# A change to a kernel

A Trainium2 kernel in raw Bass. Each change is traced through the code before it is run; then its result is given, and at the end why.

## The inputs

From the reference program:

~~~python
D_MODEL = 1024
BATCH = 1
SEQ = 256
DEPTH = 2
MEM_LEN = 256
HEAD_DIM = 64
SELF_WIDTH = 3 * D_MODEL // 4
N_MOBA_HEADS = SELF_WIDTH // HEAD_DIM
N_DIFF_HEADS = SELF_WIDTH // (2 * HEAD_DIM)
N_MEM_HEADS = 4
MEM_WIDTH = N_MEM_HEADS * HEAD_DIM
A_IN = 3 * SELF_WIDTH + MEM_WIDTH
B_IN = SELF_WIDTH + MEM_WIDTH
D_FF = 4 * D_MODEL
MOBA_BLOCK = 256
MOBA_TOPK = 3
Q_BLOCK = 128
MOBA_Q_CHUNK = 32
ROPE_THETA = 10000.0
EPS = 1e-6
NEG = -1e30
N_A_LAYERS = DEPTH // 2
N_B_LAYERS = DEPTH - N_A_LAYERS
N_HEADS = 16
HEAD_DIM_2 = D_MODEL // N_HEADS
D_FF_2 = ((8 * D_MODEL // 3 + 127) // 128) * 128
CONV_WIDTH = 3
CHUNK = 64
N_A_LAYERS_2 = DEPTH // 2
N_B_LAYERS_2 = DEPTH - N_A_LAYERS_2
RMS_EPS = 1e-6
FORGET_BIAS = 3.0
_drawn_inputs = setup_inputs
def setup_inputs(seed=0):
    out = dict(first_inputs(seed))
    for name, value in second_inputs(seed + 1).items():
        if name != "x":
            out[name + "_2"] = value
    return out
def setup_inputs(seed=0):
    import zlib
    import numpy as np
    out = dict(_drawn_inputs(seed))
    spreads = {}
    factors = {'a_lambda': 4.633,
     'a_subln': 2.685,
     'a_mem_norm': 8.0,
     'kv_norm': 6.894,
     'b_norm_attn': 8.0,
     'b_mem_norm': 8.0,
     'b_norm_mlp': 3.401,
     'fox_pre_g_2': 2.785}
    for name, (base, spread) in spreads.items():
        noise = np.random.default_rng([zlib.crc32(name.encode()), seed]).standard_normal(out[name].shape)
        drawn = base * np.exp(spread * noise) if base else spread * noise
        out[name] = __import__('jax').numpy.asarray(drawn.astype(out[name].dtype))
    for name, factor in factors.items():
        out[name] = (out[name] * factor).astype(out[name].dtype)
    return out
~~~

## The kernel

This version passes the check below. Parts that the changes do not touch are left out, as marked.

~~~python
import math
from contextlib import ExitStack
import numpy as np
import concourse.bass as bass
from concourse import mybir
P = 128
D = 1024
TOK = 256
KT = D // P
HEAD = 64
SELF_W = 3 * D // 4
MEM_W = D - SELF_W
# ... lines 13 to 30 left out
TOKEN_K = {"out_sb": KT, "down_sb": D_FF2 // P, "out_fox": KT, "down_fox": D_FF2 // P}
TOKEN_WIDTH = D // 2
def token_units(name):
    k_tiles = range(0, TOKEN_K[name], 2)
# ... lines 35 to 38 left out
    plan, unit, tile = {}, 0, 0
# ... lines 40 to 42 left out
        plan[name] = dict(name=name, tiles=tiles, ks=ks, unit=unit, tile=tile, body=body, trips=tiles // body,
                          units=TOKEN_K.get(name, tiles * len(ks)), values=values)
# ... lines 45 to 47 left out
def value_units(name):
    units, first = [], 0
    for group, width in enumerate(VALUE_GROUPS[name]):
        per = D // width
# ... lines 52 to 59 left out
    plan, n, t, tiles, plain = {}, 0, 0, 0, 0
# ... lines 61 to 73 left out
        plan[name] = rows
    return plan
def build_program(nc, ins, out):
    f32, f32r = mybir.dt.float32, mybir.dt.float32r
    ALU, ACT, AX = mybir.AluOpType, mybir.ActivationFunctionType, mybir.AxisListType
    plan, heads = stream_plan(), attention_plan()
# ... lines 80 to 82 left out
    with ctx:
        def sb(name, shape, dt=f32):
            return ctx.enter_context(nc.sbuf_tensor(name, shape, dt))
        def sem(name):
            return ctx.enter_context(nc.semaphore(name))
        raw = sb("raw", [P, RING, KT * P])
        w_hi = sb("w_hi", [P, RING, KT * P], f32r)
        w_lo = sb("w_lo", [P, RING, KT * P], f32r)
        X = sb("X", [P, KT, TOK])
# ... lines 92 to 99 stand in the diff
        wf_hi = sb("wf_hi", [P, KT, P], f32r)
        wf_lo = sb("wf_lo", [P, KT, P], f32r)
        token_cols = sb("token_cols", [P, 16])
        sb("lead_ident", [P, 32])
# ... lines 104 to 124 left out
        log_ms = sb("log_ms", [P, TOK])
        rstd = sb("rstd", [P, TOK])
# ... lines 127 to 131 left out
        with ExitStack() as mlp:
# ... lines 133 to 136 left out
            prod = mlp_sb("prod", [P, 2, TOK])
        a_hi, a_lo = a[:, 0], a[:, 1]
# ... lines 139 to 144 left out
        u_buf = H[:, 0:4, :]
        m_buf = H[:, 4:6, :]
        gate = H[:, 6:8, :]
# ... lines 148 to 150 left out
        Z = sb("Z", [P, 16, TOK])
# ... lines 152 to 165 left out
        bank = [ctx.enter_context(nc.psum_tensor(f"bank{b}", [P, 2 * TOK], f32)) for b in range(8)]
# ... lines 167 to 179 left out
        units_done = sem("units_done")
        tile_out = sem("tile_out")
# ... lines 182 to 184 left out
        rstd_ready = sem("rstd_ready")
# ... lines 186 to 217 left out
        prod_ready = sem("prod_ready")
        a_hi_ready = sem("a_hi_ready")
# ... lines 220 to 238 left out
        xr_done = sem("xr_done")
        xr_out = sem("xr_out")
        gain_in = sem("gain_in")
# ... lines 242 to 247 stand in the diff
        y_first_ready = sem("y_first_ready")
        y_rstd = sem("y_rstd")
        x_new = sem("x_new")
# ... lines 251 to 254 left out
        OPERANDS = {"mem_a": (0, 1), "in_a": (8, 1), "mem_b": (16, 1), "up_a": (24, 1), "in_b": (32, 2),
                    "q_b": (33, 2), "up_b": (48, 1), "in_sb": (56, 1), "up_sb": (64, 1), "in_fox": (72, 2),
                    "q_fox": (73, 2), "up_fox": (88, 1)}
        GAIN_OF = {"mem_a": "a_mem_norm", "mem_b": "b_mem_norm", "in_a": "a_norm_attn", "up_a": "a_norm_mlp",
# ... lines 259 to 261 left out
        NORMS = {n: i for i, n in enumerate(
            ["in_a", "mem_a", "up_a", "in_b", "up_b", "in_sb", "final", "up_sb",
             "in_fox", "up_fox"])}
        MS_AFTER = {"in_a": 3, "up_a": 1, "in_b": 2, "up_b": 1, "in_sb": 3, "up_sb": 1, "in_fox": 3,
# ... lines 266 to 282 left out
        def operand_count(name, i, per, k):
            first, step = OPERANDS[name]
            return i * (per * step) + (first + step * k + 1)
# ... lines 286 to 292 stand in the diff
                          (0, 1): 3 if name.startswith("out") else 2, (1, 1): 4} for name in TOKEN_K}
        X_NEW = ((1, 2, 3, 6), (4, 5, 7, 8))
        MEMORY_K, LAST_K = (SELF_W // P, SELF_W // P + 1), SELF_W // P - 1
# ... lines 296 to 308 left out
        def in_turns(x):
            return x.rearrange("p (h a) -> p a h", h=2)
        def halves_of(x):
            return x.rearrange("p (h a) -> p h a", h=2)
        def product(b):
            return bank[b][:, 0:TOK].rearrange("p (a h) -> p h a", h=2)
        def conv_u(b):
            return bank[4 + b % 2][:, 0:TOK]
        def high_and_low(x, k):
            return x[:, :, k, :].rearrange("p s (h a) -> p s a h", h=2)
        def low_product(b):
            return bank[b][:, TOK:2 * TOK].rearrange("p (a h) -> p h a", h=2)
# ... lines 321 to 365 left out
        def _(sp):
# ... lines 367 to 379 left out
            def load(g, f, part, free, slot):
                at, k = sum(g["ks"][:part]), g["ks"][part]
# ... lines 382 to 384 left out
            def rotate(name, j):
# ... lines 386 to 389 left out
                at = 2 * (pair % 2)
# ... lines 391 to 394 left out
            def forget_rows(j):
# ... lines 396 to 400 left out
                at = 2 * (j % 2)
# ... lines 402 to 408 left out
            for name in order:
                g = plan[name]
                nk, body = len(g["ks"]), g["body"]
# ... lines 412 to 447 left out
            for piece in range(4):
                tt, half = piece // 2, piece % 2
                part = slice(half * TOKEN_WIDTH, (half + 1) * TOKEN_WIDTH)
# ... lines 451 to 454 left out
        def _(pe):
# ... lines 456 to 548 left out
            def token_gemm(name, src_hi, src_lo, operand_tile, start=0, stop=None):
# ... lines 550 to 562 left out
                for s, (group, k0) in list(enumerate(units))[start:stop]:
# ... lines 564 to 596 left out
                    last.then_inc(units_done, 1)
            def out_part(name, s, k_tiles):
                g = plan[name]
                slot, dst = (g["unit"] + s) % RING, bank[OUT_BANK[s]][:, 0:TOK]
                for k in k_tiles:
                    if k == MEMORY_K[0]:
                        pe.wait_ge(lo_ready, g["unit"] + s + 1)
                        if OUT_BANK[s] < 2:
                            pe.wait_ge(tile_out, g["tile"] + s - 1)
# ... lines 606 to 612 left out
                    if k == LAST_K:
                        last.then_inc(units_done, 1)
            def out_tiles(name, parts):
# ... lines 616 to 618 left out
                for s in range(RING, g["tiles"]):
                    slot, dst = (g["unit"] + s) % RING, bank[OUT_BANK[s % RING]][:, 0:TOK]
                    pe.wait_ge(lo_ready, g["unit"] + s + 1)
                    pe.wait_ge(tile_out, g["tile"] + s - RING + 1)
                    for k in range(KT):
                        w = slice(k * P, (k + 1) * P)
                        nc.tensor.matmul(dst, w_hi[:, slot, w], in_turns(o_hi[:, k, :]), start=k == 0, stop=False)
                        nc.tensor.matmul(dst, w_hi[:, slot, w], in_turns(o_lo[:, k, :]), start=False, stop=False)
                        last = nc.tensor.matmul(dst, w_lo[:, slot, w], in_turns(o_hi[:, k, :]), start=False, stop=k == KT - 1)
                    last.then_inc(units_done, 1)
            def gemm(name, src_hi, src_lo, operand_tile=None):
# ... lines 630 to 636 stand in the diff
                            pe.wait_ge(first_lo, s + 1)
                        else:
                            pe.wait_ge(lo_ready, i * (body * nk) + (g["unit"] + s + 1))
                        if part == 0 and g["tile"]:
                            pe.wait_ge(tile_out, i * body + (g["tile"] + s // nk - banks + 1))
                        at, slot, k_tiles = sum(g["ks"][:part]), (g["unit"] + s) % RING, g["ks"][part]
                        if name in DOWN_OF:
                            pe.wait_ge(a_ready, RING + PRODUCTS[DOWN_OF[name]] + at + k_tiles)
                        for k in range(k_tiles):
                            w = slice(k * P, (k + 1) * P)
                            begin, end = part == 0 and k == 0, part == nk - 1 and k == k_tiles - 1
                            dst = bank[b][:, 0:TOK]
                            if name == "mem_a" and s < 2 and k == KT // 2:
                                pe.wait_ge(lo_ready, s + 1)
                            if s == 0 and operand_tile is not None:
# ... lines 652 to 659 stand in the diff
                                                        start=False, stop=False)
                                if not begin:
                                    last = nc.tensor.matmul(both, w_hi[:, slot, w], pair, start=False, stop=end)
                                continue
                            nc.tensor.matmul(dst, w_hi[:, slot, w], in_turns(src_hi[:, at + k, :]), start=begin, stop=False)
                            nc.tensor.matmul(dst, w_hi[:, slot, w], in_turns(src_lo[:, at + k, :]), start=False, stop=False)
                            last = nc.tensor.matmul(dst, w_lo[:, slot, w], in_turns(src_hi[:, at + k, :]), start=False,
                                                    stop=end)
                        last.then_inc(units_done, 1)
                        if first and s == MS_AFTER.get(name):
                            mean_square()
                def together():
                    units = MS_AFTER[name] + 1
                    first_rows(name)
                    for k in range(KT):
                        pe.wait_ge(h_hi, operand_count(name, 0, 0, k))
                        w = slice(k * P, (k + 1) * P)
                        for s in range(units):
                            if k == 0:
                                pe.wait_ge(lo_ready, g["unit"] + s + 1)
                                pe.wait_ge(tile_out, g["tile"] + s - banks + 1)
# ... lines 681 to 684 left out
                        for s in range(units):
# ... lines 686 to 688 left out
                            if k == KT - 1:
                                last.then_inc(units_done, 1)
# ... lines 691 to 693 left out
                    pe.wait_ge(tile_out, g["tile"] + units - banks + 1)
                    keep_warm(ones, 1)
                    trip(0, done=units)
                peeled = name in OPERANDS
                if name in TOGETHER:
                    together()
# ... lines 700 to 707 stand in the diff
                    pe.wait_ge(x_mean_ready, TOKEN_NORMS.index(norm) + 1)
                    pe.wait_ge(rstd_ready, n_ms[0])
                    for tt in range(2):
# ... lines 711 to 717 left out
                if n_ms[0]:
                    pe.wait_ge(rstd_ready, n_ms[0])
# ... lines 720 to 904 left out
        def run_projection(eng, name, lead, split, before=None, after=None, middle=None, opening=()):
            g = plan[name]
            nk, body = len(g["ks"]), g["body"]
            per = body * nk
            at = order.index(name)
            following = plan[order[at + 1]] if at + 1 < len(order) else None
            def trip(i, first, last):
                held = []
                start = 0
                if first and name in TOGETHER:
                    for what, s in opening:
                        if what == "split":
                            split(i, per, g["unit"] + s + lead, g["ks"][0])
                        elif what == "middle":
                            middle[s]()
                        else:
                            {"before": before, "after": after}[what](i, g["unit"] + s + 1, s, first)
# ... lines 922 to 928 stand in the diff
                    if not last or ahead < per:
                        split(i, per, g["unit"] + ahead, g["ks"][ahead % nk])
                    elif following is not None:
                        split(i, per, g["unit"] + ahead, following["ks"][(ahead - per) % len(following["ks"])])
                    if holds:
# ... lines 934 to 939 stand in the diff
                        for tile in held:
                            for work in (before, after):
                                if work is not None:
                                    work(*tile)
            peel = name in MS_AFTER
            if peel and g["trips"] > 1:
                trip(0, True, False)
# ... lines 947 to 955 left out
        def _(act):
            steps, n_norm, n_vt, n_columns, early = [0], [0], [0], [0], set()
            def link(instruction):
                steps[0] += 1
                instruction.then_inc(act_step, 1)
                act.wait_ge(act_step, steps[0])
            def split(i, per_trip, unit, k):
# ... lines 963 to 967 left out
                if unit >= RING:
                    act.wait_ge(units_done, i * per_trip + (unit - RING + 1))
                nc.scalar.copy(w_hi[:, slot, 0:k * P], raw[:, slot, 0:k * P]).then_inc(hi_ready, 1)
            def high(name, src, dst, i, per, k):
                nc.scalar.activation(dst[:, i * per + k, :], src[:, i * per + k, :], ACT.Identity,
                                     scale=gain(GAIN_OF[name], i * per + k)).then_inc(h_hi, 1)
# ... lines 974 to 989 left out
            def stream_tile(name, operands, norm, behind=None):
                per = plan[name]["body"]
                def tile(i, done, b, first):
                    act.wait_ge(tile_out, i * per + (plan[name]["tile"] + b + 1))
                    for operand, dst in operands:
                        high(operand, X, dst, i, per, b)
                    at = i * (per * TOK) + b * TOK
                    if norm == "in_sb":
                        x = X[:].rearrange("p k t -> p (k t)")[:, bass.ds(at, TOK)]
                        both_squared(x, joint_root[:, bass.ds(i * per + b, 1)], i, 2 * per, 2 * b)
                        if behind is not None and (i, b) == behind[:2]:
                            behind[2]()
                        return
                    squared(norm, X[:].rearrange("p k t -> p (k t)")[:, bass.ds(at, TOK)], i, per, b)
                return tile
            def token_stage(name, entry=()):
# ... lines 1006 to 1008 left out
                def output_squared(group, tt):
# ... lines 1010 to 1014 left out
                    nc.scalar.activation(junk, bank[TOKEN_BANK[group, tt]][:, 0:TOKEN_WIDTH], ACT.Square,
                                         scale=D ** -0.5,
                                         accum_out=y_part[:, group, tt:tt + 1]).then_inc(y_squared, 1)
                def output_scale(tt):
# ... lines 1019 to 1022 left out
                    nc.scalar.activation(y_scale[:, tt:tt + 1], y_log[:, tt:tt + 1], ACT.Exp,
                                         scale=-0.5).then_inc(y_rstd, 1)
# ... lines 1025 to 1042 left out
            def new_operands(t, operands):
                junk = square[:].rearrange("p b c -> p (b c)")
                for k in range(KT):
                    act.wait_ge(xt_done, KT * t + k + 1)
                    for operand, dst in operands:
                        nc.scalar.activation(dst[:, k, :], transposed_x(k), ACT.Identity,
                                             scale=gain(GAIN_OF[operand], k)).then_inc(h_hi, 1)
# ... lines 1050 to 1062 left out
            def out_projection(name, operand):
                g = plan[name]
                for s in range(g["tiles"]):
                    if s < RING:
                        split(0, RING, g["unit"] + s + RING, KT)
                    act.wait_ge(tile_out, g["tile"] + s + 1)
                    high(operand, X, h2_hi, 0, 0, s)
                    squared(operand, X[:, s, :], 0, 0, s)
                    if s >= RING:
# ... lines 1072 to 1081 stand in the diff
                nc.scalar.copy(a_hi[:, i * 2 + pair, :], prod[:, pair % 2, :]).then_inc(a_hi_ready, 1)
            def conv_gelu(name):
                base, tap0, first_tile = PRODUCTS[name], FIRST_TAP[name], plan[name]["tile"]
                layer = 0 if name == "up_sb" else 1
                def tile(i, done, b, first):
                    pair = b // 2
                    act.wait_ge(tile_out, i * 4 + (first_tile + b + 1))
                    act.wait_ge(prod_ready, i * 2 + (base + pair - 1))
                    nc.scalar.activation(c_buf2[:, b, :], conv_u(b), ACT.Identity,
                                         scale=conv[:, layer, 2, bass.ds(i * 4 + b, 1)],
                                         bias=conv[:, layer, 3, bass.ds(i * 4 + b, 1)]).then_inc(tap2_ready, 1)
                    if not (first and b < 2):
                        act.wait_ge(taps_done, i * 4 + (tap0 + b - 1))
                    nc.scalar.activation(m_buf[:, b % 2, :], conv_u(b), ACT.Identity,
                                         scale=conv[:, layer, 0, bass.ds(i * 4 + b, 1)]).then_inc(m_ready, 1)
                    if b % 2:
                        act.wait_ge(taps_done, i * 4 + (tap0 + b))
                        nc.scalar.activation(gate[:, pair, :], c_buf2[:, b - 1, :],
                                             ACT.Gelu_apprx_tanh).then_inc(gelu_ready, 1)
                        if not (first and b == 1):
                            conv_high(name, i, b - 1)
                return tile
            def project(name, before=None, after=None, middle=None):
                run_projection(act, name, RING, split, before, after, middle,
                               [("middle", 0), ("split", 0), ("middle", 1), ("after", 0), ("split", 1),
                                ("after", 1)])
            def norm_scale(columns=False):
                act.wait_ge(ms_done, n_norm[0] + 1)
                token = list(NORMS)[n_norm[0]] in TOKEN_NORMS
                scale = 1.0 if token else 1.0 / D
                eps = joint_eps if n_norm[0] == NORMS["in_sb"] else eps_col[:]
                dst = rstd_mem if n_norm[0] in (NORMS["mem_a"], NORMS["final"]) else rstd
                src = bank[6 if n_norm[0] == NORMS["final"] else 7][:, 0:TOK]
                if columns:
                    act.wait_ge(v_out, VALUE_PIECES * n_columns[0])
                    n_columns[0] += 1
                    link(nc.scalar.activation(log_ms_col[:], x_mean if token else bank[7][:, TOK:TOK + 2], ACT.Ln,
                                              scale=scale, bias=eps))
                    nc.scalar.activation(rstd_col[:], log_ms_col[:], ACT.Exp, scale=-0.5).then_inc(col_ready, 1)
# ... lines 1121 to 1127 stand in the diff
            def load_exp():
                nc.scalar.preload_act_table_set("natural_log_exp_and_others")
            def load_gate():
                act.wait_ge(prod_ready, PRODUCTS["up_b"] + D_FF // P)
# ... lines 1132 to 1140 left out
            def memory_squares(tiles):
                for k in tiles:
                    nc.scalar.activation(mem_square[:, k, :], ZM[:, k, :], ACT.Square).then_inc(sq_done, 1)
            def lambda_exponentials():
                act.wait_ge(lam_ready, 1)
                nc.scalar.activation(lam_exp[:], lam_sum[:], ACT.Exp).then_inc(lam_ready, 1)
            def values(name, middle=None):
                g = plan[name]
                units = value_units(name)
                for s, (group, first, width, k_tiles) in enumerate(units):
# ... lines 1151 to 1163 left out
                    if k_tiles.stop == KT:
                        act.wait_ge(units_done, g["unit"] + s + 1)
                        act.wait_ge(col_ready, n_columns[0])
                        for tt in range(2):
                            nc.scalar.activation(v_tok[:, tt, first:first + width],
                                                 bank[2 * group + tt][:, 0:width], ACT.Identity,
                                                 scale=rstd_col[:, tt:tt + 1]).then_inc(v_out, 1)
# ... lines 1171 to 1187 left out
            def attention(name):
# ... lines 1189 to 1238 left out
                def sub_scale(u):
# ... lines 1240 to 1243 left out
                    link(nc.scalar.activation(log_ms[:], bank[2][:, j % 2 * TOK:(j % 2 + 1) * TOK], ACT.Ln,
                                              scale=1.0 / (2 * HEAD), bias=eps_col[:]))
# ... lines 1246 to 1276 left out
            nc.scalar.copy(w_hi[:, 0, FIRST], raw[:, 0, FIRST]).then_inc(first_hi, 1)
# ... lines 1278 to 1282 left out
            nc.scalar.copy(w_hi[:, 0, FIRST.stop:], raw[:, 0, FIRST.stop:]).then_inc(hi_ready, 1)
# ... lines 1284 to 1287 left out
            nc.scalar.copy(w_hi[:, 1, FIRST], raw[:, 1, FIRST]).then_inc(first_hi, 1)
            nc.scalar.copy(w_hi[:, 1, FIRST.stop:], raw[:, 1, FIRST.stop:]).then_inc(hi_ready, 1)
# ... lines 1290 to 1301 left out
            for u in range(1, RING):
                for k in (2 * u - 2, 2 * u - 1):
                    squared("in_a", X[:, k, :], 0, 0, k)
                split(0, RING, RING + u, KT)
            for k in (6, 7):
                squared("in_a", X[:, k, :], 0, 0, k)
            values("in_a")
            fused("in_a", lambda s: query_key_tile("in_a", s), attention("in_a"), 3,
# ... lines 1310 to 1322 stand in the diff
            values("in_sb")
            fused("in_sb", lambda s: query_key_tile("in_sb", s), attention("in_sb"), 3,
                  {(0, 0): lambda: residual_half(1),
                   (10, 1): lambda: split_early(plan["out_sb"]["unit"] + RING)})
            token_stage("out_sb")
            new_operands(0, [("up_sb", h2_hi)])
            project("up_sb", after=conv_gelu("up_sb"), middle=(norm_scale, load_gelu))
            token_stage("down_sb", {0: lambda: conv_high("up_sb", plan["up_sb"]["trips"], 0), 1: load_exp})
            new_operands(1, [("in_fox", h1_hi), ("q_fox", h2_hi)])
# ... lines 1332 to 1343 left out
        def _(dve):
            steps, early = [0], set()
            def link(instruction):
                steps[0] += 1
                instruction.then_inc(dve_step, 1)
                dve.wait_ge(dve_step, steps[0])
            def split(i, per_trip, unit, k):
# ... lines 1351 to 1355 left out
                nc.vector.tensor_tensor(w_lo[:, slot, 0:k * P], raw[:, slot, 0:k * P],
                                        w_hi[:, slot, 0:k * P].bitcast(f32), ALU.subtract).then_inc(lo_ready, 1)
# ... lines 1358 to 1361 left out
            def evict(name, s):
# ... lines 1363 to 1366 left out
                dst, scale = (Z[:, s, :] if s < 16 else None), rstd
                memory = s - (g["tiles"] - g["values"])
                if memory >= 0:
                    dst, scale = ZM[:, 4 + memory, :], rstd_mem
# ... lines 1371 to 1392 left out
            def second_half(u):
                dve.wait_ge(hi_ready, u + 1)
                nc.vector.tensor_tensor(w_lo[:, u, FIRST.stop:], raw[:, u, FIRST.stop:],
                                        w_hi[:, u, FIRST.stop:].bitcast(f32), ALU.subtract).then_inc(lo_ready, 1)
            def memory_sums():
                total = mem_square[:, KT // 2, :]
                dve.wait_ge(sq_done, KT * NORMS["mem_a"] + KT)
                for k in range(KT // 2 + 1, KT - 1):
                    link(nc.vector.tensor_tensor(total, total, mem_square[:, k, :], ALU.add))
                nc.vector.tensor_tensor(total, total, mem_square[:, KT - 1, :], ALU.add).then_inc(mem_added, 1)
            def scale_memory():
                dve.wait_ge(rstd_ready, NORMS["mem_a"] + 1)
                dve.wait_ge(h_lo, operand_count("mem_b", 0, 0, KT - 1))
                dve.wait_ge(sum_done, 2 * KT)
                for u in range(RING):
                    nc.vector.tensor_tensor(ZM[:, u, :], Z[:, 8 + u, :], rstd_mem[:],
                                            ALU.mult).then_inc(mem_scaled, 1)
            def take_memory(u):
                dve.wait_ge(units_done, u + 1)
                nc.vector.tensor_copy(halves_of(Z[:, 8 + u, :]), product(u)).then_inc(tile_out, 1)
            def low(name, src, dst_hi, dst_lo, i, per, k):
                at = i * per + k
                dve.wait_ge(h_hi, operand_count(name, i, per, k))
                nc.vector.scalar_tensor_tensor(dst_lo[:, at, :], src[:, at, :], gain(GAIN_OF[name], at),
                                               dst_hi[:, at, :].bitcast(f32), ALU.mult,
                                               ALU.subtract).then_inc(h_lo, 1)
# ... lines 1419 to 1429 stand in the diff
                        behind[2]()
                return tile
            def out_projection(name, operand):
                g = plan[name]
                for s in range(g["tiles"]):
                    dve.wait_ge(units_done, g["unit"] + s + 1)
                    x = halves_of(X[:, s, :])
                    nc.vector.tensor_tensor(x, product(OUT_BANK[s % RING]), x, ALU.add).then_inc(tile_out, 1)
# ... lines 1438 to 1441 left out
                low(operand, X, h2_hi, h2_lo, 0, 0, g["tiles"] - 1)
                split(0, RING, g["unit"] + g["tiles"] + RING - 2, KT)
            def split_product(i, per, m, slot, dst):
                dve.wait_ge(prod_ready, i * per + (m + 1))
                dve.wait_ge(a_hi_ready, i * per + (m + 1))
                nc.vector.tensor_tensor(a_lo[:, dst, :], prod[:, slot, :], a_hi[:, dst, :].bitcast(f32),
                                        ALU.subtract).then_inc(a_ready, 1)
            def relu(name):
# ... lines 1450 to 1462 stand in the diff
            def conv_taps(name):
                tap0, first_tile = FIRST_TAP[name], plan[name]["tile"]
                layer = 0 if name == "up_sb" else 1
                def before(i, done, b, first):
                    dve.wait_ge(units_done, done)
                    dve.wait_ge(rstd_ready, NORMS[name] + 1)
# ... lines 1469 to 1471 left out
                    nc.vector.tensor_tensor(halves_of(conv_u(b)), product(b), halves_of(rstd[:]),
                                            ALU.mult).then_inc(tile_out, 1)
                def after(i, done, b, first):
                    dve.wait_ge(m_ready, i * 4 + (tap0 + b + 1))
                    dve.wait_ge(tap2_ready, i * 4 + (tap0 + b + 1))
                    dve.wait_ge(tile_out, i * 4 + (first_tile + b + 1))
                    nc.vector.scalar_tensor_tensor(c_buf2[:, b, 1:TOK], conv_u(b)[:, 0:TOK - 1],
                                                   conv[:, layer, 1, bass.ds(i * 4 + b, 1)],
                                                   c_buf2[:, b, 1:TOK], ALU.mult, ALU.add).then_inc(tap1_ready, 1)
# ... lines 1481 to 1483 left out
            def project(name, before=None, after=None):
                run_projection(dve, name, RING - 1, split, before, after, None,
                               [("split", 0), ("before", 0), ("before", 1), ("split", 1), ("after", 0),
                                ("after", 1)])
            def join_gains():
                final, pre = (gains[:, GAINS.index(name), :] for name in ("final_norm", "sb_pre_g_2"))
                nc.vector.memset(joint_eps, EPS * EPS)
                nc.vector.tensor_tensor(joint_root, final, final, ALU.mult).then_inc(gain_squared, 1)
                nc.vector.tensor_tensor(joint_gain, final, pre, ALU.mult).then_inc(gain_joined, 1)
                dve.wait_ge(gain_joined, 1)
            def final_rows(tiles):
                dve.wait_ge(rstd_ready, NORMS["final"] + 1)
# ... lines 1496 to 1498 left out
            def token_stage(name, operands=(), entry=()):
# ... lines 1500 to 1502 left out
                def output(group, tt):
                    if tt == 0 and group == 0:
                        dve.wait_ge(gain_in, 32 if t < 2 else 64)
                    part = slice(group * TOKEN_WIDTH, (group + 1) * TOKEN_WIDTH)
# ... lines 1507 to 1509 left out
                def update(tt, first, width):
                    part = slice(first, first + width)
# ... lines 1512 to 1578 left out
            def attention(name):
# ... lines 1580 to 1614 left out
                def normalised(u):
# ... lines 1616 to 1623 left out
                    for qt, cols in enumerate(query_tiles(u)):
                        p = p_buf[:, n % 4, cols]
                        if second:
                            last = nc.vector.scalar_tensor_tensor(p, p, rcp[:, qt:qt + 1],
# ... lines 1628 to 1727 left out
            def lambda_sums():
                dve.wait_ge(consts_in, 16 * len(CONSTS))
                nc.vector.tensor_scalar(subln_s[:], subln[:], 1.0 - LAM_INIT, None, ALU.mult)
                for pair in range(2):
                    last = nc.vector.tensor_tensor(lam_prod[:, pair, :], lam_in[:, 2 * pair, :],
                                                   lam_in[:, 2 * pair + 1, :], ALU.mult)
                link(last)
                nc.vector.tensor_reduce(lam_sum[:], lam_prod[:], AX.X, ALU.add).then_inc(lam_ready, 1)
            def lambda_difference():
                dve.wait_ge(lam_ready, 2)
                link(nc.vector.tensor_tensor(neg_lam[:], lam_exp[:, 1:2], lam_exp[:, 0:1], ALU.subtract))
                nc.vector.tensor_scalar(neg_lam[:], neg_lam[:], -LAM_INIT, None, ALU.add).then_inc(lam_ready, 1)
                dve.wait_ge(lam_ready, 3)
            values("in_a", {1: lambda: memory_lows(0), 3: memory_sums, 4: lambda: memory_lows(KT // 2)})
            dve.wait_ge(tile_out, RING)
            fused("in_a", lambda s: query_key_tile("in_a", s), attention("in_a"), 3,
# ... lines 1744 to 1749 stand in the diff
                  {(9, 0): lambda: split_early("out_b")})
# ... lines 1751 to 1756 stand in the diff
            fused("in_sb", lambda s: query_key_tile("in_sb", s), attention("in_sb"), 3,
                  {(8, 0): lambda: split(0, RING, plan["out_sb"]["unit"] + RING - 2, KT),
                   (10, 0): lambda: split_early("out_sb"), (11, 0): lambda: split_early("out_sb", RING)})
            token_stage("out_sb", [("up_sb", h2_hi, h2_lo)])
            project("up_sb", *conv_taps("up_sb"))
            token_stage("down_sb", [("in_fox", h1_hi, h1_lo), ("q_fox", h2_hi, h2_lo)],
                        {0: lambda: conv_low("up_sb", plan["up_sb"]["trips"], 0)})
            values("in_fox")
            dve.wait_ge(f_logits, 1)
            dve.wait_ge(rstd_ready, NORMS["in_fox"] + 1)
            link(nc.vector.tensor_tensor(halves_of(f_x), product(6), halves_of(rstd[:]), ALU.mult))
            link(nc.vector.tensor_scalar(f_x, f_x, b_f[:], -1.0, ALU.add, ALU.mult))
            nc.vector.scalar_tensor_tensor(f_n, f_x, -1.0, f_x, ALU.mult, ALU.min).then_inc(f_abs, 1)
# ... lines 1770 to 1772 left out
            nc.vector.tensor_scalar(f_x, f_sum, 1.0 / SCALE, None, ALU.mult).then_inc(f_cum, 1)
# ... lines 1774 to 1778 left out
        def _(pool):
            steps, n_odd = [0], [0]
            def link(instruction):
                steps[0] += 1
                instruction.then_inc(pool_step, 1)
                pool.wait_ge(pool_step, steps[0])
            def sum_squares(norm):
# ... lines 1786 to 1789 left out
                def add(i, b, first):
# ... lines 1791 to 1801 left out
            def memory_sums():
# ... lines 1803 to 1808 left out
                nc.gpsimd.tensor_tensor(rstd_mem[:], rstd_mem[:], mem_square[:, 3, :],
                                        ALU.add).then_inc(sum_done, KT)
            def sum_both():
# ... lines 1812 to 1815 left out
                with pool.Fori(0, KT) as i:
                    for b, total in enumerate((sumsq, rstd_mem)):
                        pool.wait_ge(sq_done, i * 2 + (KT * n + b + 1))
                        pool.wait_ge(sum_done, i * 2 + (KT * n + b))
                        nc.gpsimd.tensor_tensor(total[:], total[:], square[:, b, :], ALU.add).then_inc(sum_done, 1)
            def rope(layer):
                for j in range(ROPE_PAIRS):
                    pair = ROPE_PAIRS * layer + j
                    z = Z[:, 2 + 2 * j:4 + 2 * j, :]
                    pool.wait_ge(tile_out, plan[("in_a", "in_b")[layer]]["tile"] + 2 * j + 4)
                    if pair:
                        pool.wait_ge(roped, pair)
                    nc.gpsimd.tensor_tensor(turned, z, rope_c[:].unsqueeze(1).broadcast_to([P, 2, TOK]),
                                            ALU.mult).then_inc(cos_done, 1)
            def stick_weights():
                for u in heads["stick"][:SUMMED]:
# ... lines 1832 to 1835 left out
                    nc.gpsimd.tensor_tensor(c, c, s_buf[:, n % 4, 0:whole], ALU.add).then_inc(arg_ready, 1)
            def forget_masks():
                for u in heads["forget"]:
                    n, j = u["n"], u["j"]
                    kept = forget_buf[:, n % 4, :].rearrange("p (a c) -> p a c", c=P)
                    pool.wait_ge(f_row_in[j % 2], 16 * (j // 2 + 1))
                    nc.gpsimd.tensor_tensor(kept[:, 2:4, :], kept[:, 0:2, :],
                                            mask_in[:, 0:P].unsqueeze(1).broadcast_to([P, 2, P]),
# ... lines 1844 to 1855 stand in the diff
                    for b in range(4):
                        pair = base + b // 2
                        pool.wait_ge(m_ready, i * 4 + (tap0 + b + 1))
                        pool.wait_ge(tap1_ready, i * 4 + (tap0 + b + 1))
                        c = c_buf2[:, b, 2:TOK]
                        nc.gpsimd.tensor_tensor(c, c, m_buf[:, b % 2, 0:TOK - 2], ALU.add).then_inc(taps_done, 1)
                        if b % 2:
                            pool.wait_ge(taps_done, i * 4 + (tap0 + b + 1))
                            pool.wait_ge(gelu_ready, i * 2 + (pair - PRODUCTS["up_sb"] + 1))
                            pool.wait_ge(a_ready, i * 2 + (pair + RING - 1))
                            nc.gpsimd.tensor_tensor(prod[:, b // 2, :], gate[:, b // 2, :], c_buf2[:, b, :],
                                                    ALU.mult).then_inc(prod_ready, 1)
# ... lines 1868 to 1913 left out
def kernel(**inputs):
# ... lines 1915 to 1941 left out
    def row(name):
        base, _, at = name.partition(".")
# ... lines 1944 to 1952 left out
    for at in (0, HEAD):
# ... lines 1954 to 1966 left out
~~~

## The check

Each version is built for the chip and then run in the instruction-level simulator with its race detector on. The run must end, and the outputs must be finite and agree with the reference within bounds. A version can fail by a data race, a semaphore race, a deadlock, NaN or inf, wrong values, a read of memory that it has not written, or a refusal by the build. The simulator fills memory that was never written with NaN and refuses most reads of bytes that still belong to an earlier tile.

## Change 1, to the kernel above

~~~diff
--- before.py
+++ after.py
@@ -92,8 +92,8 @@
         sb("lead_h1", [P, 48])
         h1_hi = sb("h1_hi", [P, KT, TOK], f32r)
         h1_lo = sb("h1_lo", [P, KT, TOK], f32r)
-        h2_hi = sb("h2_hi", [P, KT, TOK], f32r)
-        h2_lo = sb("h2_lo", [P, KT, TOK], f32r)
+        h2 = sb("h2", [P, 2, KT, TOK], f32r)
+        h2_hi, h2_lo = h2[:, 0], h2[:, 1]
         H = sb("H", [P, KT, TOK])
         ZM = sb("ZM", [P, KT, TOK])
         mv_tok = sb("mv_tok", [P, 2, 2, MEM_W])
@@ -242,6 +242,8 @@
         gain_squared = sem("gain_squared")
         gain_joined = sem("gain_joined")
         high_added = sem("high_added")
+        low_copied = sem("low_copied")
+        cut_off = sem("cut_off")
         mem_added = sem("mem_added")
         y_half = sem("y_half")
         y_squared = sem("y_squared")
@@ -286,7 +288,9 @@
         PRODUCTS = {"up_a": 0, "up_b": D_FF // P, "up_sb": 2 * D_FF // P, "up_fox": 2 * D_FF // P + D_FF2 // P}
         DOWN_OF = {"down_a": "up_a", "down_b": "up_b"}
         FIRST_TAP = {"up_sb": 0, "up_fox": 2 * D_FF2 // P}
-        WIDE = {"down_a": 0, "down_b": D // P}
+        WIDE = ("down_a", "down_b")
+        HALVES_ADDED = {"down_a": 0, "down_b": 3 * (D // P - 1)}
+        RELU = ("up_a", "up_b")
         OUT_BANK = (0, 1, 4, 5)
         FIRST = slice(0, KT * P // 2)
         SQUARED = {name: {(0, 0): 1, (1, 0): 2 if name.startswith("out") else 3,
@@ -630,7 +634,7 @@
                 g = plan[name]
                 nk, body = len(g["ks"]), g["body"]
                 banks = RING if nk == 1 else 2
-                def trip(i, first=False, done=0):
+                def trip(i, first=False, done=0, last_trip=False):
                     for s in range(done, body * nk):
                         part, b = s % nk, s // nk % banks
                         if name == "mem_a" and s < 2:
@@ -652,8 +656,8 @@
                                 pe.wait_ge(*operand_tile(k))
                             if first and s == 0:
                                 pe.wait_ge(h_lo, operand_count(name, 0, 0, k))
-                            if name in WIDE:
-                                both, pair = bank[b][:], high_and_low(a, at + k)
+                            if (name in WIDE and not (last_trip and b == 1)) or name in RELU:
+                                both, pair = bank[b][:], high_and_low(a if name in WIDE else h2, at + k)
                                 if begin:
                                     nc.tensor.matmul(both, w_hi[:, slot, w], pair, start=True, stop=False)
                                 last = nc.tensor.matmul(dst, w_lo[:, slot, w], in_turns(src_hi[:, at + k, :]),
@@ -700,8 +704,10 @@
                 elif peeled or g["trips"] == 1:
                     trip(0, peeled)
                 if g["trips"] > 1:
-                    with pe.Fori(1 if peeled else 0, g["trips"]) as i:
+                    with pe.Fori(1 if peeled else 0, g["trips"] - (name in WIDE)) as i:
                         trip(i)
+                if name in WIDE:
+                    trip(g["trips"] - 1, last_trip=True)
             def mean_square(columns=False):
                 norm = list(NORMS)[n_ms[0]]
                 if norm in TOKEN_NORMS:
@@ -922,7 +928,7 @@
                     start = MS_AFTER[name] + 1
                 for s in range(start, per):
                     ahead = s + lead
-                    holds = first and name in MS_AFTER and s <= MS_AFTER[name]
+                    holds = first and name in MS_AFTER and name not in RELU and s <= MS_AFTER[name]
                     finished = (i, i * per + (g["unit"] + s + 1), s // nk, first)
                     if before is not None and s % nk == nk - 1 and not holds:
                         before(*finished)
@@ -934,6 +940,8 @@
                         held.append(finished)
                     elif after is not None and s % nk == nk - 1:
                         after(*finished)
+                    if first and name in RELU and s == MS_AFTER[name] and middle is not None:
+                        middle()
                     if holds and s == MS_AFTER[name]:
                         if middle is not None:
                             middle()
@@ -1072,10 +1080,17 @@
                         split(0, RING, g["unit"] + s + RING, KT)
             def relu(name):
                 base, first_tile = PRODUCTS[name], plan[name]["tile"]
-                def tile(i, done, b, first):
-                    act.wait_ge(tile_out, i * 4 + (first_tile + b + 1))
-                    nc.scalar.activation(a_hi[:, i * 4 + b, :], u_buf[:, b, :], ACT.Square).then_inc(a_hi_ready, 1)
-                return tile
+                def low_copy(i, done, b, first):
+                    act.wait_ge(units_done, done)
+                    act.wait_ge(tile_out, i * 4 + (first_tile + b - 1))
+                    nc.scalar.copy(m_buf[:, b % 2, :], bank[b][:, TOK:2 * TOK]).then_inc(low_copied, 1)
+                def tile_before(i, done, b, first):
+                    if not (first and b == 0):
+                        relu_high(name, i, b - 1)
+                return low_copy, tile_before
+            def relu_high(name, i, b):
+                act.wait_ge(prod_ready, i * 4 + (PRODUCTS[name] + b + 1))
+                nc.scalar.copy(a_hi[:, i * 4 + b, :], prod[:, b % 2, :]).then_inc(a_hi_ready, 1)
             def conv_high(name, i, b):
                 pair = b // 2 - 1
                 act.wait_ge(prod_ready, i * 2 + (PRODUCTS[name] + pair + 1))
@@ -1121,7 +1136,8 @@
                 if n_norm[0] == NORMS["final"]:
                     act.wait_ge(rstd_ready, n_norm[0])
                 link(nc.scalar.activation(log_ms[:], src, ACT.Ln, scale=scale, bias=eps))
-                nc.scalar.activation(dst[:], log_ms[:], ACT.Exp, scale=-0.5).then_inc(rstd_ready, 1)
+                power = -1.0 if list(NORMS)[n_norm[0]] in RELU else -0.5
+                nc.scalar.activation(dst[:], log_ms[:], ACT.Exp, scale=power).then_inc(rstd_ready, 1)
                 n_norm[0] += 1
             def load_gelu():
                 nc.scalar.preload_act_table(ACT.Gelu_apprx_tanh)
@@ -1310,13 +1326,15 @@
                   {(0, 0): norm_scale, (0, 1): lambda_exponentials,
                    (1, 1): lambda: copy_values(mv_tok[:, 0], 0, 2)})
             out_projection("out_a", "up_a")
-            project("up_a", after=relu("up_a"), middle=norm_scale)
+            project("up_a", *relu("up_a"), middle=norm_scale)
+            relu_high("up_a", plan["up_a"]["trips"] - 1, 3)
             project("down_a", before=stream_tile("down_a", [("in_b", h1_hi), ("q_b", h2_hi)], "in_b"))
             values("in_b")
             copy_values(mv_tok[:, 1], 0, 2)
             fused("in_b", lambda s: query_key_tile("in_b", s), attention("in_b"), 2)
             out_projection("out_b", "up_b")
-            project("up_b", after=relu("up_b"), middle=norm_scale)
+            project("up_b", *relu("up_b"), middle=norm_scale)
+            relu_high("up_b", plan["up_b"]["trips"] - 1, 3)
             join_gains()
             load_gate()
             project("down_b", before=stream_tile("down_b", [("in_sb", h1_hi)], "in_sb", (1, 1, gate_high)))
@@ -1419,11 +1437,21 @@
             def residual(name, operands, behind=None):
                 per = plan[name]["body"]
                 def tile(i, done, b, first):
+                    x, y, scale = X[:, i * per + b, :], m_buf[:, b, :], halves_of(rstd[:])
+                    dve.wait_ge(rstd_ready, NORMS[DOWN_OF[name]] + 1)
                     dve.wait_ge(units_done, done)
-                    x = halves_of(X[:, i * per + b, :])
-                    nc.vector.tensor_tensor(x, product(b), x, ALU.add).then_inc(high_added, 1)
-                    dve.wait_ge(high_added, i * per + (WIDE[name] + b + 1))
-                    nc.vector.tensor_tensor(x, low_product(b), x, ALU.add).then_inc(tile_out, 1)
+                    if isinstance(i, int) and (i, b) == (plan[name]["trips"] - 1, 1):
+                        link(nc.vector.tensor_tensor(halves_of(y), product(b), scale, ALU.mult))
+                        nc.vector.tensor_tensor(x, x, y, ALU.add).then_inc(tile_out, 1)
+                    else:
+                        added = i * (3 * per) + (HALVES_ADDED[name] + 3 * b)
+                        z = gate[:, b, :]
+                        nc.vector.tensor_tensor(halves_of(y), low_product(b), scale, ALU.mult).then_inc(high_added, 1)
+                        nc.vector.tensor_tensor(halves_of(z), product(b), scale, ALU.mult).then_inc(high_added, 1)
+                        dve.wait_ge(high_added, added + 2)
+                        nc.vector.tensor_tensor(x, x, y, ALU.add).then_inc(high_added, 1)
+                        dve.wait_ge(high_added, added + 3)
+                        nc.vector.tensor_tensor(x, x, z, ALU.add).then_inc(tile_out, 1)
                     for operand, hi, lo in operands:
                         low(operand, X, hi, lo, i, per, b)
                     if behind is not None and (i, b) == behind[:2]:
@@ -1450,13 +1478,16 @@
                 base = PRODUCTS[name]
                 def before(i, done, b, first):
                     dve.wait_ge(units_done, done)
-                    dve.wait_ge(rstd_ready, NORMS[name] + 1)
+                    dve.wait_ge(low_copied, i * 4 + (base + b + 1))
                     dve.wait_ge(a_ready, i * 4 + (base + b + 1))
-                    nc.vector.scalar_tensor_tensor(halves_of(u_buf[:, b, :]), product(b), 0.0, halves_of(rstd[:]),
-                                                   ALU.max, ALU.mult).then_inc(tile_out, 1)
+                    low = m_buf[:, b % 2, :].rearrange("p (a h) -> p h a", h=2)
+                    nc.vector.tensor_tensor(halves_of(u_buf[:, b, :]), product(b), low, ALU.add).then_inc(tile_out, 1)
                 def after(i, done, b, first):
-                    split_product(i, 4, base + b, b % 2, i * 4 + b)
+                    if not (first and b == 0):
+                        relu_low(name, i, b - 1)
                 return before, after
+            def relu_low(name, i, b):
+                split_product(i, 4, PRODUCTS[name] + b, b % 2, i * 4 + b)
             def conv_low(name, i, b):
                 pair = b // 2 - 1
                 split_product(i, 2, PRODUCTS[name] + pair, pair % 2, i * 2 + pair)
@@ -1744,6 +1775,7 @@
                   {(0, 0): scale_memory, (0, 1): lambda_sums, (1, 1): lambda_difference, (10, 1): lambda: split_early("out_a")})
             out_projection("out_a", "up_a")
             project("up_a", *relu("up_a"))
+            relu_low("up_a", plan["up_a"]["trips"] - 1, 3)
             project("down_a", before=residual("down_a", [("in_b", h1_hi, h1_lo), ("q_b", h2_hi, h2_lo)]))
             values("in_b")
             fused("in_b", lambda s: query_key_tile("in_b", s), attention("in_b"), 2,
@@ -1751,6 +1783,7 @@
             out_projection("out_b", "up_b")
             project("up_b", *relu("up_b"))
             join_gains()
+            relu_low("up_b", plan["up_b"]["trips"] - 1, 3)
             project("down_b", before=residual("down_b", [("in_sb", h1_hi, h1_lo)], (2, 0, gate_low)))
             values("in_sb", {4: lambda: final_rows(range(0, 3)), 5: lambda: final_rows(range(3, 6)),
                              6: lambda: final_rows(range(6, KT))})
@@ -1844,12 +1877,14 @@
                                             ALU.add).then_inc(f_ready, 1)
             def relu(name):
                 base, first_tile = PRODUCTS[name], plan[name]["tile"]
-                with pool.Fori(0, plan[name]["trips"]) as i:
+                for i in range(plan[name]["trips"]):
                     for b in range(4):
                         pool.wait_ge(tile_out, i * 4 + (first_tile + b + 1))
                         pool.wait_ge(a_ready, i * 4 + (base + b + RING - 1))
-                        nc.gpsimd.tensor_tensor(prod[:, b % 2, :], u_buf[:, b, :], u_buf[:, b, :],
-                                                ALU.mult).then_inc(prod_ready, 1)
+                        u = u_buf[:, b, :]
+                        nc.gpsimd.tensor_scalar(u, u, 0.0, None, ALU.max).then_inc(cut_off, 1)
+                        pool.wait_ge(cut_off, i * 4 + (base + b + 1))
+                        nc.gpsimd.tensor_tensor(prod[:, b % 2, :], u, u, ALU.mult).then_inc(prod_ready, 1)
             def conv_products(name):
                 base, tap0 = PRODUCTS[name], FIRST_TAP[name]
                 def trip(i):
~~~

### Trace

1. The diff, hunk by hunk.
- h2: `h2_hi`, `h2_lo` become views of one `h2` [P,2,KT,TOK].
- Semaphores: `low_copied` and `cut_off` are new.
- `WIDE` becomes a tuple; `HALVES_ADDED` and `RELU` are new.
- gemm: `last_trip`; the two-half path also serves up_a/up_b, in banks 0-3, columns 0:512. The last down trip is peeled.
- run_projection: no holding for `RELU`; `middle` runs after s == `MS_AFTER`.
- ACT: `low_copy`, `relu_high`; `norm_scale` power -1.
- DVE: residual scales by `rstd` through `m_buf` and `gate`; relu adds the halves; `relu_low` lags by one tile.
- Pool: loop unrolled, max in place on `u_buf`, then square.

2. Algebra. Previously relu(p)*r was squared. Now relu(p)^2 goes through the down projection and its result is multiplied by `rstd`. With `power = -1.0`, exp(-ln(ms+eps)) is r^2, and r > 0, so relu(p r)^2 = r^2 relu(p)^2. The scale is per token, so it commutes with the down matmul. The values agree.

3. h2 layout. The size is unchanged: 2*8*256*4 = 16 KiB per partition. `high_and_low(h2, k)` gives [P,2,a,h], 512 moving columns, into `bank[b][:]`, 2 KiB, exactly one bank. `a` already took this route from the same kind of tensor. Before the first pair at s = 0 stands `pe.wait_ge(h_lo, operand_count(name, 0, 0, k))`; DVE's `low` follows `h_hi`, so both halves of `h2` are written.

4. Accumulation at up_a. For k=0, the wide matmul has start=True and clears and writes both halves; `w_lo` adds to the low columns. For k=1..7, `w_lo` adds, then `both` adds, with stop at k=7, and `last` carries `units_done`. No second start falls in the bank: one group only. Is bank reuse ordered? up_a s=0 waits `tile_out` at tile-3, meaning out tiles 0..4 are finished, and bank 0 was last used by out tile 4. For s=1, tile-2 covers tile 5. These hold for the whole bank.

5. PSUM sharing between ACT and DVE. ACT reads `bank[b][:, TOK:2*TOK]` after `units_done`. DVE reads the same bank only after `dve.wait_ge(low_copied, i * 4 + (base + b + 1))`. PE rewrites the bank after `tile_out`, which follows both. There is no collision in these banks. DVE has one PSUM input and one SBUF input, which is legal.

6. `m_buf` reuse in up. Tile n waits `tile_out` >= first_tile+n-1, so tile n-2, the last reader of slot n%2, is finished. For n=0 the value is first_tile-1 and is met already. The copy keeps bank order (a h), and DVE views it as "p (a h) -> p h a", matching `product(b)`.

7. Pool. Tile n: `cut_off` reaches base+n+1 by the max, and the square waits for exactly that value. `prod` slot n%2 needs `a_ready` >= base+n+3. The consumer's `RING + PRODUCTS...` shows a start offset of 4, so that means tile n-2 is split. DVE overwrites `u_buf[b]` after `a_ready` base+n+1, tile n-4 split, whose `prod_ready` followed both Pool instructions. For up_b, base is 32 and the counters continue from 32. Elementwise max on GpSimd touches SBUF only.

8. Lagged splits. At i=1, b=0: `relu_low` gets b=-1, slot (-1)%2=1, destination 3, wait `prod_ready` >= 4+base. That is tile 3, correct. `relu_high` waits 1*4+base-1+1, the same. After the project, trip 7, b=3 finishes tile 31, with value 32+base. Total a_ready is 32 per layer, as the down waits need.

9. Could the order deadlock? ACT at n: `low_copy(n)` needs tile_out of n-2; the split needs units_done of n; `relu_high(n-1)` needs prod n-1. Pool's n-1 needs tile_out n-1 and the a_lo of n-3, made by DVE at n-2. DVE's `before(n)` needs low_copied n, issued before ACT's split. No step looks forward. At n=1 ACT runs `norm_scale` after `relu_high(0)`; PE issues `mean_square()` after s=1 and needs no later ACT result in the printed lines. Pool's order of norm sum and relu is not printed. For up_b, DVE runs `join_gains()` before the last `relu_low`; its printed wait is on its own increment. Pool's tile 31 needs a_ready 66 = 4+62, met by DVE at s=31, so `load_gate`'s wait for 64 products is reachable.

10. `rstd` lifetime. The removed `rstd_ready` wait in `before` goes with the removed read. Residual waits `NORMS[DOWN_OF[name]] + 1`: 3 for up_a, 5 for up_b, the positions in the norm order. The next write to `rstd` needs a mean square over every X tile, hence every `tile_out`, and each multiplication precedes its tile's `tile_out` through `high_added` or `link`. Ordered.

11. Residual counts, with `m_buf` two slots and body 2, so 4 trips. Tile (0,0): increments 1, 2, wait 2; x+y gives 3, wait 3; then x+z. Tile (2,1): added = 12+3 = 15. Tile (3,0): 18, ending at 21. Tile (3,1) adds none, and down_b starts at 3*(8-1) = 21. The RAW pairs on y, z and x all have waits.

12. The last tile. PE runs `trip(3, last_trip=True)`; at b=1 it writes only 256 columns with all three products. DVE's test needs an int i for the last trip. The peeling lines 947-955 are left out, but `trip(i, first, last)` uses a Python `last`, and `behind` compares i with numbers, both fitting an int. If so, `low_product` is not read for that tile.

13. Do `m_buf` and `gate` hold something else during down_b? The gate weights are loaded after `load_gate`'s wait on the last product; their destination is left out. That wait fits a buffer Pool last reads, such as `u_buf`, and not H[4:8], which no printed line used in the old up_b. `gate` is later written by the gelu, long after the final residual. Nothing printed contradicts this.

14. The `low` local name: `low` shadows the function only inside `before`, which does not call it. The `WIDE[name]` use is gone from the printed lines.

15. Weighing. No fault was followed to a failure. The riskiest new access is ACT's read of the upper half of a bank beside DVE's read of the lower half, closed by the `low_copied` wait; next is the scratch in H[4:8], whose other users are partly unseen. The forecast is a pass.

Verdict before the run: it passes the check (chance of passing: 80 in 100).

### Result

The version passed the check. It also gave the right result on a Trainium2 chip.

## Why change 1 passed

A near version failed with a data race:

~~~text
PsumBankConflict: PSUM bank conflict (core 0): DVE READ(bank0) and the earlier PE WRITE(bank0) both use PSUM bank 0, partitions 0-31, and nothing orders them: the earlier instruction is PE instruction #1501 and engine DVE is only synchronized with PE instructions through #1493.
Prior Instruction I-2256 :  PE Matmult out=[dt.float32@bank0_set:[[512, 128], [1, 256]]] in=[dt.float32r@a_set+7936:[[16384, 128], [1, 128], [128, 2]], dt.float32r@w_lo_set+3968:[[4096, 128], [1, 128]]] start_tensor_calc=False stop_tensor_calc=True tile_size=(128, 128) tile_position=(0, 0)  update:S[units_done]++1
[cut]
~~~

From that version to this one (the hunks that bear on the fault; 7 others are left out):

~~~diff
--- before.py
+++ after.py
@@ -647,17 +647,4 @@
                         if name in DOWN_OF:
                             pe.wait_ge(a_ready, RING + PRODUCTS[DOWN_OF[name]] + at + k_tiles)
-                        if name in WIDE and part == nk - 1:
-                            both, dst = bank[b][:], bank[b][:, 0:TOK]
-                            for k in range(k_tiles):
-                                w = slice(k * P, (k + 1) * P)
-                                last = nc.tensor.matmul(both, w_hi[:, slot, w], high_and_low(a, at + k), start=False,
-                                                        stop=k == k_tiles - 1)
-                            last.then_inc(low_done, 1)
-                            for k in range(k_tiles):
-                                w = slice(k * P, (k + 1) * P)
-                                last = nc.tensor.matmul(dst, w_lo[:, slot, w], in_turns(src_hi[:, at + k, :]),
-                                                        start=False, stop=k == k_tiles - 1, skip_group_check=True)
-                            last.then_inc(units_done, 1)
-                            continue
                         for k in range(k_tiles):
                             w = slice(k * P, (k + 1) * P)
@@ -1450,15 +1439,18 @@
                 def tile(i, done, b, first):
                     x, y, scale = X[:, i * per + b, :], m_buf[:, b, :], halves_of(rstd[:])
-                    added = i * (3 * per) + 3 * (WIDE[name] + b)
                     dve.wait_ge(rstd_ready, NORMS[DOWN_OF[name]] + 1)
-                    dve.wait_ge(low_done, i * per + (WIDE[name] + b + 1))
-                    nc.vector.tensor_tensor(halves_of(y), low_product(b), scale, ALU.mult).then_inc(high_added, 1)
-                    dve.wait_ge(high_added, added + 1)
-                    nc.vector.tensor_tensor(x, x, y, ALU.add).then_inc(high_added, 1)
-                    dve.wait_ge(high_added, added + 2)
                     dve.wait_ge(units_done, done)
-                    nc.vector.tensor_tensor(halves_of(y), product(b), scale, ALU.mult).then_inc(high_added, 1)
-                    dve.wait_ge(high_added, added + 3)
-                    nc.vector.tensor_tensor(x, x, y, ALU.add).then_inc(tile_out, 1)
+                    if isinstance(i, int) and (i, b) == (plan[name]["trips"] - 1, 1):
+                        link(nc.vector.tensor_tensor(halves_of(y), product(b), scale, ALU.mult))
+                        nc.vector.tensor_tensor(x, x, y, ALU.add).then_inc(tile_out, 1)
+                    else:
+                        added = i * (3 * per) + (HALVES_ADDED[name] + 3 * b)
+                        z = gate[:, b, :]
+                        nc.vector.tensor_tensor(halves_of(y), low_product(b), scale, ALU.mult).then_inc(high_added, 1)
+                        nc.vector.tensor_tensor(halves_of(z), product(b), scale, ALU.mult).then_inc(high_added, 1)
+                        dve.wait_ge(high_added, added + 2)
+                        nc.vector.tensor_tensor(x, x, y, ALU.add).then_inc(high_added, 1)
+                        dve.wait_ge(high_added, added + 3)
+                        nc.vector.tensor_tensor(x, x, z, ALU.add).then_inc(tile_out, 1)
                     for operand, hi, lo in operands:
                         low(operand, X, hi, lo, i, per, b)
~~~

The easiest break is `residual`'s read of a down bank. `low_product(b)` and `product(b)` are different columns of one 2 KiB bank, and PE's `w_lo` matmuls write only the first 256. A wait that covers the low half alone would leave PE writing the bank while DVE reads it.

The near version did that. Its PE ran the last part's `both` matmuls, incremented `low_done`, then ran the `w_lo` matmuls ending in `units_done`. DVE waited `low_done` and read `low_product(b)`. The message names PE #1501, a 256-column write to bank0 from `w_lo` that updates `units_done`, with DVE ordered only through #1493. The gap of 8 likely is the eight `w_lo` matmuls after `low_done`. The DVE read is likely `low_product(b)`.

Here `dve.wait_ge(units_done, done)` stands before both reads, and `units_done` is attached to the last matmul of the tile. PE returns to the bank only after `tile_out`, which the final addition raises. The rule, from the message and the Trainium skill's PSUM page, is that two engines conflict by bank and 32-partition quadrant, disjoint columns included.

In up_a and up_b the same danger between ACT and DVE is closed by `dve.wait_ge(low_copied, i * 4 + (base + b + 1))`. This version also ran correctly on a chip; no chip run of the near version is shown.

The trace in hindsight. The forecast was right. Step 5 decided the up banks, but no step closed the place where the near version broke: steps 11 and 12 count `high_added` and the peeled tile without testing `dve.wait_ge(units_done, done)` against PE's writes to the down bank. Step 15 ranked the ACT/DVE pair as riskiest instead.

Step 9 is false in "met by DVE at s=31": the wait for 66 needs 62 splits, the last being up_b's tile 29. `after` at s calls `relu_low` for s-1, so s=30 meets it.

Step 12's integer `i` and step 13's guess about H[4:8] rested on left-out lines. The passing run settles both for this program, as it does step 9's doubt about Pool's order.

To carry over. When a matmul fills two column halves of one PSUM bank and another engine reads one half, check that its wait covers PE's last write to the whole bank, not only to the columns read.
